# A change to a kernel

A Trainium2 kernel in Tile. Each change is traced through the code before it is run; then its result is given, and at the end why.

## The inputs

From the reference program:

~~~python
D_MODEL = 1024
BATCH = 1
SEQ = 2048
DEPTH = 1
DEC_BATCH = 8
DEC_SEQ = 4
PAST_LEN = 2048
PAGE_SIZE = 128
ATT_HEAD_DIM = 64
ATT_HEADS = (D_MODEL // 2) // ATT_HEAD_DIM
ATT_KV_HEADS = ATT_HEADS // 4
ATT_GROUP = ATT_HEADS // ATT_KV_HEADS
ATT_WIDTH = ATT_HEADS * ATT_HEAD_DIM
WINDOW = 128
NUM_BUCKETS = 32
MAX_DISTANCE = 128
HG_KEY = 128
HG_VAL = 128
HG_HEADS = (D_MODEL // 2) // HG_VAL
HG_WIDTH = HG_HEADS * HG_VAL
HG_FDIM = HG_HEADS * HG_KEY
HG_CHUNK = 64
MIX_WIDTH = ATT_WIDTH + HG_WIDTH
D_FF = ((8 * D_MODEL // 3 + 127) // 128) * 128
CONV_W = 3
RMS_EPS = 1e-6
SPLITS = (ATT_WIDTH, ATT_KV_HEADS * ATT_HEAD_DIM, ATT_KV_HEADS * ATT_HEAD_DIM,
          HG_FDIM, HG_FDIM, HG_WIDTH, HG_WIDTH)
PROJ_WIDTH = sum(SPLITS)
SPLIT_IDX = [sum(SPLITS[:i + 1]) for i in range(len(SPLITS) - 1)]
kernel_name = 'hymba_swa_sink_hgrn2_convffn_step'
_first_inputs = setup_inputs
_narrow_inputs = setup_inputs
~~~

The reference program's inputs, by name, type and shape:

~~~text
x_prompt: float32 [1, 2048, 1024]
x_sample: float32 [8, 4, 1024]
cache_k_win: float32 [1, 8, 128, 2, 64]
cache_v_win: float32 [1, 8, 128, 2, 64]
state_hgrn: float32 [1, 8, 4, 128, 128]
state_conv: float32 [1, 8, 2, 2816]
norm1_g: float32 [1, 1024]
w_in: float32 [1, 1024, 2816]
attn_sinks: float32 [1, 8]
rel_bias: float32 [32, 8]
lb_gamma: float32 [2, 512]
attn_out_g: float32 [1, 512]
hg_out_g: float32 [1, 512]
w_out: float32 [1, 1024, 1024]
norm2_g: float32 [1, 1024]
w_ffn_in: float32 [1, 1024, 5632]
conv_w: float32 [1, 3, 2816]
conv_b: float32 [1, 2816]
w_ffn_out: float32 [1, 2816, 1024]
final_g: float32 [1024]
~~~

## The kernel

This version passes the check below. Parts that the changes do not touch are left out, as marked.

~~~python
from contextlib import ExitStack
import numpy as np
import concourse.bass as bass
import concourse.tile as tile
from concourse import mybir
from concourse._compat import with_exitstack
F32 = mybir.dt.float32
F32R = mybir.dt.float32r
I32 = mybir.dt.int32
AF = mybir.ActivationFunctionType
ALU = mybir.AluOpType
AX = mybir.AxisListType
P = 128
SEQ = 2048
NS = 32
KT = 8
NH = 4
DFF = 2816
NFF = DFF // P
EPS = 1e-6
# ... lines 21 to 27 stand in the diff
    if _g:
        F_ORDER += [(f"w_fo{_g - 1}", _v, 512) for _v in range(4)]
    F_ORDER += [("w_fi", 4 * _g + 2, 1024), ("w_fi", 4 * _g + 3, 1024)]
F_LAST = [(f"w_fo{NFF // 2 - 1}", _v, 512) for _v in range(4)]
XTRA = 544
TQ = [512, 512, 512, 544]
BLK = [[(0, 512)]] * 3 + [[(0, 272), (272, 272)]]
V_N1, V_N2, V_NF, V_AG, V_HG, V_LB, V_CW, V_CB, V_SK, V_SR = 0, 8, 16, 24, 28, 32, 40, 106, 128, 136
V_N = 137
# ... lines 37 to 40 left out
def hybrid_step(ctx, tc, ins, outs):
# ... lines 42 to 44 left out
    cst = ctx.enter_context(tc.tile_pool(name="cst", bufs=1))
    wp = ctx.enter_context(tc.tile_pool(name="wp", bufs=2))
    xp = ctx.enter_context(tc.tile_pool(name="xp", bufs=1))
    sp = ctx.enter_context(tc.tile_pool(name="sp", bufs=1))
    pg = ctx.enter_context(tc.tile_pool(name="pg", bufs=1, space=bass.MemoryType.PSUM))
    pm = ctx.enter_context(tc.tile_pool(name="pm", bufs=1, space=bass.MemoryType.PSUM))
    dp = ctx.enter_context(tc.tile_pool(name="dp", bufs=1, space=bass.MemoryType.DRAM))
    NX, NA, NB, NL = 48, 8, 7, 4
    NRAW, NPAIR = 2, 3
    def xx(shape, name, dt=F32):
        return xp.tile(shape, dt, tag="xx", name=name, bufs=NX)
    def ta(shape, name, dt=F32):
        return xp.tile(shape, dt, tag="ta", name=name, bufs=NA)
    def tb(shape, name, dt=F32):
        return xp.tile(shape, dt, tag="tb", name=name, bufs=NB)
    def ld(shape, name, dt=F32):
        return xp.tile(shape, dt, tag="ld", name=name, bufs=NL)
# ... lines 62 to 72 stand in the diff
    def hilo(src, hi, lo):
        act(hi, src, AF.Copy)
        dve.tensor_tensor(out=lo, in0=src, in1=hi.bitcast(F32), op=ALU.subtract)
    order = []
    for half in range(2):
        for q in (2 * half, 2 * half + 1):
            order += [("w_in", u, 1024) for u in A_ORDER]
        for q in (2 * half, 2 * half + 1):
            order += [("w_out", u, 1024) for u in range(KT)]
        order += F_ORDER + F_LAST * (1 + half)
    wtiles = {}
# ... lines 84 to 139 stand in the diff
            n += 1
            for x in names:
                step(x)
        if n > 1:
            drained.append((names, n))
    drained = []
    vec = cst.tile([P, V_N], F32, tag="vec", name="vec")
# ... lines 147 to 149 left out
    ident = con[:, C_ID:C_ID + P]
# ... lines 151 to 155 left out
    def rms_rstd(acc, q, dim, name, pcs=None):
        r = tb([P, TQ[q]], f"rs_{name}")
        for o, n in (BLK[q] if pcs is None else pcs):
            ps = mbank([P, n], f"ss_{name}")
            nc.tensor.matmul(ps, lhsT=ones, rhs=acc[:, o:o + n], start=True, stop=True)
            act(r[:, o:o + n], ps, AF.Ln, scale=1.0 / dim, bias=epsc)
# ... lines 162 to 197 stand in the diff
    def load_x(q, k, alloc=ld):
        t = alloc([P, TQ[q]], f"xr{q}_{k}_")
        nc.sync.dma_start(t, ins[f"x{q}"][:, k, :])
        return t
    def norm1_sum(q):
# ... lines 203 to 213 stand in the diff
    lanes["n"].append(norm1(0))
    drain("n")
    xraw.clear()
    lmask = cst.tile([P, 64 * 7 + P], I32, tag="lmask", name="lmask")
    nc.sync.dma_start(lmask, ins["lmask"])
    one_b = xx([32, 392], "one_b")
    nc.sync.dma_start(one_b, ins["one_b"])
    msk_b = xx([8, 384], "msk_b")
    nc.sync.dma_start(msk_b, ins["msk_b"])
# ... lines 223 to 245 stand in the diff
        for z in range(2):
            nc.sync.dma_start(sel[z], ins["sel"][:, 4 * z:4 * z + 4, :])
        sps = mbank([P, 132], "sps")
        for h in range(8):
            nc.tensor.matmul(sps, lhsT=sel[h // 4][:, h % 4, :], rhs=bias[h // 2][0:4, h % 2, 0:132],
# ... lines 251 to 283 left out
    cst_s = cst.tile([P, NFF, 8, 2], F32, tag="cst_s", name="cst_s")
    nc.sync.dma_start(cst_s, ins["conv_s"])
    kprev = [None]
# ... lines 287 to 299 stand in the diff
        st = {}
        st["k"] = kh, kl = xx([P, T], f"kh{q}", F32R), xx([P, T], f"kl{q}", F32R)
        vt = st["vt"] = xx([P, T], f"vt{q}")
        st["kraw"] = sp.tile([P, P + NS], F32, tag="kraw", name="kraw", bufs=1) if q == 3 else None
        for u in range(6):
            if u == 2:
                drain("a")
                qo = st["qo"] = xp.tile([P, 4, T], F32, tag="qo", name=f"qo{q}", bufs=1)
            w = take("w_in", u, P)
            for o, n, ps in prod(q, "w_in", u, w, xn[q], "ga"):
                if u == 0:
                    hi, lo = kh[:, o:o + n], kl[:, o:o + n]
# ... lines 312 to 323 left out
    def attention(q, st):
        (kh, kl), vt, qo = st["k"], st["vt"], st["qo"]
        kj = kprev[0]
        vp = []
        def pad_v(j):
# ... lines 329 to 335 stand in the diff
            vp.append(v)
        if kj is not None:
            for t, s in zip(kj, (kh, kl)):
# ... lines 339 to 348 left out
        def scores(j, kv):
            has = not (q == 0 and j == 0)
            nk = 256 if has else P
            if j == 0:
                kc = kj if has else (kh[:, 0:P], kl[:, 0:P])
            else:
                kc = (kh[:, (j - 1) * P:(j + 1) * P], kl[:, (j - 1) * P:(j + 1) * P])
            vb = [vlast if j == 0 else vp[j - 1], vp[j]] if has else [vp[j]]
# ... lines 357 to 362 stand in the diff
                for c2 in range(2):
                    c = 2 * hp + c2
                    for i, (a, b) in enumerate(((qh, kc[0]), (qh, kc[1]), (ql, kc[0]))):
                        nc.tensor.matmul(sps_[:, c2, :], lhsT=a[r, c, :], rhs=b[r, :],
# ... lines 367 to 435 stand in the diff
                dve.tensor_copy(t[:, 0:P], s[:, 384:512].bitcast(F32))
# ... lines 437 to 443 stand in the diff
            attention_sample(qo, st["kraw"], vt, bias_s)
            yield
# ... lines 446 to 451 stand in the diff
        for c in range(4):
            t = xx([P, TQ[q]], f"mix{q}_{c}")
# ... lines 454 to 459 stand in the diff
        nc.sync.dma_start(outs["nks"], kraw[:, P:P + NS])
        nc.sync.dma_start(outs["nvs"], vt[:, 512:544])
        qbd = xx([P, 8, 4, 2, 4], "qbd")
        dve.memset(qbd, 0.0)
        for kv in range(2):
# ... lines 465 to 477 left out
        vs = xx([NS, P], "vs")
        act(vs, vps, AF.Copy)
        ops = obank([P, 8, 4, 2, 4], "opss")
        for z in range(2):
            sps_ = sbank([P, 160], "spss")
            for b in range(4):
                lq = qbd[:, 4 * z + b].rearrange("p t v c -> p (t v c)")
                nc.tensor.matmul(sps_[32 * b:32 * b + 32, 0:P], lhsT=lq, rhs=ck[z][:, b, :], start=True, stop=True)
                nc.tensor.matmul(sps_[32 * b:32 * b + 32, P:160], lhsT=lq, rhs=kraw[:, P:P + NS], start=True, stop=True)
            p_ = xx([P, 160], "pps")
            dve.tensor_tensor(out=p_, in0=sps_, in1=bias_s[:, z, :], op=ALU.add)
            mx = small([P, 1], "mxs")
            sink = vec[:, V_SR:V_SR + 1]
            dve.tensor_reduce(out=mx, in_=p_, axis=AX.X, op=ALU.max)
            dve.tensor_tensor(out=mx, in0=mx, in1=sink, op=ALU.max)
            ngm = small([P, 1], "ngms")
            dve.tensor_scalar(out=ngm, in0=mx, scalar1=-1.0, scalar2=None, op0=ALU.mult)
            es = small([P, 1], "ess")
            den = small([P, 1], "dens")
            dve.tensor_tensor(out=es, in0=sink, in1=mx, op=ALU.subtract)
            act(es, es, AF.Exp)
            act(p_, p_, AF.Exp, bias=ngm, accum_out=den)
            dve.tensor_tensor(out=den, in0=den, in1=es, op=ALU.add)
            dve.reciprocal(den, den)
            dve.tensor_scalar(out=p_, in0=p_, scalar1=den, scalar2=None, op0=ALU.mult)
            t1 = mbank([P, P], "t1")
# ... lines 504 to 514 left out
        for kv in range(2):
# ... lines 516 to 518 left out
    def val_proj(q):
        xh, xl = xn[q]
        vh = [xx([P, 512], f"vh{q}{j}") for j in range(4)]
        if q == 3:
            vh.append(xx([NS, 512], "vhs"))
        for g in range(2):
            ws = [take("w_in", 6 + 2 * g + kh, 256, kh == 0) for kh in range(2)]
            for j, v in enumerate(vh):
# ... lines 527 to 529 left out
                gemm(ps, [(xh[k][:, c], xl[k][:, c], ws[k // 4][0][:, k % 4, :], ws[k // 4][1][:, k % 4, :])
                          for k in range(KT)])
                act(v[:, 256 * g:256 * g + 256], ps, AF.Copy)
                if j == len(vh) - 1:
# ... lines 534 to 566 stand in the diff
        T = TQ[q]
# ... lines 568 to 574 stand in the diff
        dve.tensor_tensor(out=qf, in0=qf, in1=qs[:, 1:T:2], op=ALU.mult)
        kk = sg
        dve.tensor_scalar(out=kk, in0=sg, scalar1=nml, scalar2=oml, op0=ALU.mult, op1=ALU.add)
        qfs = None
        if q == 3:
# ... lines 580 to 586 stand in the diff
            e = ta([P, 512], "lev")
            ev, cv_, qv, kv_ = bview(e, b), bview(cb, b), bview(qs, b), bview(kk, b)
            n = 512 // (2 * b)
            dve.tensor_tensor(out=ev, in0=cv_, in1=cv_[:, :, 0:1, b - 1:b].to_broadcast([P, n, 2, b]), op=ALU.subtract)
            act(ev[:, :, 1, :], ev[:, :, 1, :], AF.Exp)
            act(ev[:, :, 0, :], ev[:, :, 0, :], AF.Exp, scale=-1.0)
            lev[b] = e
        def level2(b):
            ev, qv, kv_ = bview(lev[b], b), bview(qs, b), bview(kk, b)
            dve.tensor_tensor(out=ev[:, :, 1, :], in0=ev[:, :, 1, :], in1=qv[:, :, 1, :], op=ALU.mult)
            dve.tensor_tensor(out=ev[:, :, 0, :], in0=ev[:, :, 0, :], in1=kv_[:, :, 0, :], op=ALU.mult)
        def pairs(b):
            ps = mbank([P, 4, 64], "lps")
            for c in range(4):
                if b == 1:
                    l, r = kk[:, c * P:(c + 1) * P], qf[:, c * 64:c * 64 + 64]
                else:
                    l = lev[b][:, c * P:(c + 1) * P]
                    r = bview(l, b, P)[:, :, 1, :]
                nc.tensor.matmul(ps[:, c, :], lhsT=l, rhs=r, start=True, stop=True)
            li = LEVELS.index(b) if b > 1 else 6
            m = lmask[:, 64 * li:64 * li + 64].rearrange("p (n b) -> p n b", b=b)
            dve.copy_predicated(out=A.rearrange("p c (n two b) -> p c n two b", two=2, b=b)[:, :, :, 1, :],
                                mask=m.unsqueeze(1).to_broadcast([P, 4, 64 // b, b]),
# ... lines 611 to 638 stand in the diff
            cs8 = cb[:, 512:544].rearrange("p (b t) -> p b t", t=4)
            dve.tensor_tensor(out=ke[:, 512:544].rearrange("p (b t) -> p b t", t=4),
                              in0=cs8[:, :, 3:4].to_broadcast([P, 8, 4]), in1=cs8, op=ALU.subtract)
        act(ke, ke, AF.Exp)
        ebl = small([P, 12], "ebl")
        act(ebl[:, 0:4], cb4[:, :, P - 1], AF.Exp)
        if q == 3:
            act(ebl[:, 4:12], cs8[:, :, 3], AF.Exp)
        lvs = None
        if q == 3:
            lvs = small([P, NS], "levs", 1)
            ev, cv_ = bview(lvs, 2, NS), bview(cb[:, 512:544], 2, NS)
# ... lines 651 to 668 stand in the diff
        for c in range(4):
            nc.tensor.matmul(ups[:, c, :], lhsT=kt[:, c, :], rhs=vh[c][:, hv], start=True, stop=True)
        ss = [state[h]]
        sm = ta([P, 3, P], "smid")
# ... lines 673 to 682 left out
        ops = obank([P, 4, P], "oph")
        for c in range(4):
            nc.tensor.matmul(ops[:, c, :], lhsT=vh[c][:, hv], rhs=A[:, c, :], start=True, stop=ss[c] is None)
            if ss[c] is not None:
                nc.tensor.matmul(ops[:, c, :], lhsT=ss[c], rhs=qe[:, c * P:(c + 1) * P], start=False, stop=True)
        osq = tb([P, T], "osq")
        act(osq[:, :512], ops.rearrange("p c t -> p (c t)"), AF.Square)
# ... lines 690 to 708 stand in the diff
        act(ev[:, :, 1, :], ev[:, :, 1, :], AF.Exp)
        act(ev[:, :, 0, :], ev[:, :, 0, :], AF.Exp, scale=-1.0)
        dve.tensor_tensor(out=ev[:, :, 1, :], in0=ev[:, :, 1, :], in1=bview(qs[:, w], 2, NS)[:, :, 1, :], op=ALU.mult)
        dve.tensor_tensor(out=ev[:, :, 0, :], in0=ev[:, :, 0, :], in1=bview(kk[:, w], 2, NS)[:, :, 0, :], op=ALU.mult)
        ps = mbank([NS, 64], "lpss")
        nc.tensor.matmul(ps[:, 0:16], lhsT=e, rhs=ev[:, :, 1, :], start=True, stop=True)
        nc.tensor.matmul(ps[:, 16:32], lhsT=kk[:, w], rhs=qfs, start=True, stop=True)
        nc.tensor.matmul(ps[:, 32:64], lhsT=kk[:, w], rhs=qs[:, w], start=True, stop=True)
        A = small([NS, NS], "amats", 1)
        dve.memset(A, 0.0)
        dve.copy_predicated(out=bview(A, 2, NS)[:, :, 1, :], mask=lmask[0:NS, 320:336].rearrange("p (n b) -> p n b", b=2),
# ... lines 720 to 729 stand in the diff
        for z in range(2):
            nc.sync.dma_start(s0[z], ins["st"][:, h, 4 * z:4 * z + 4, :])
            for b in range(4):
                bb = 4 * z + b
                nc.tensor.matmul(ops_s[:, 4 * bb:4 * bb + 4], lhsT=s0[z][:, b, :],
                                 rhs=qe[:, 512 + 4 * bb:516 + 4 * bb], start=False, stop=(bb == 7))
        for z in range(2):
            vm = ta([NS, 4, P], "vm")
            dve.tensor_tensor(out=vm, in0=vs[:, hv].unsqueeze(1).to_broadcast([NS, 4, P]),
                              in1=bm[:, 4 * z:4 * z + 4].unsqueeze(2).to_broadcast([NS, 4, P]), op=ALU.mult)
            ups = mbank([P, 4, P], "upss")
            nc.tensor.matmul(ups.rearrange("p b v -> p (b v)"), lhsT=kt, rhs=vm.rearrange("p b v -> p (b v)"),
                             start=True, stop=True)
            for b in range(4):
                dve.scalar_tensor_tensor(out=s0[z][:, b, :], in0=s0[z][:, b, :], scalar=ebl[:, 4 + 4 * z + b:5 + 4 * z + b],
                                         in1=ups[:, b, :], op0=ALU.mult, op1=ALU.add)
            nc.sync.dma_start(outs["nss"][:, h, 4 * z:4 * z + 4, :], s0[z])
        return ops_s
    bm = cst.tile([NS, 8], F32, tag="bm", name="bm")
# ... lines 749 to 784 stand in the diff
    def norm2(q):
        x2[q] = ([], [])
        return norm_hilo(q, "n2", x1[q].__getitem__, KT, V_N2, 1024, x2[q])
    def ffn_in(qs, gi, gj, j):
# ... lines 789 to 793 left out
        yt = xp.tile([P, 4, TQ[qs[1]]], F32R, tag="qo", name=f"yq{j}", bufs=1) if gj == 1 else None
        for qi, q in enumerate(qs):
            if len(x2[q][0]) < KT:
                drain("n")
            T = TQ[q]
# ... lines 799 to 820 left out
            if gj == 0:
                hi, lo = ta([P, T], "fyh", F32R), ta([P, T], "fyl", F32R)
            else:
                hi, lo = yt[:, 2 * qi, :T], yt[:, 2 * qi + 1, :T]
# ... lines 825 to 832 left out
    fi = [0]
    def ffn_out(qs, gi, ys, sums=False):
        G = len(ys)
        for v in range(4):
            wh, wl = take(f"w_fo{gi}", v, 256)
            for qi, q in enumerate(qs):
                for u2 in range(2):
# ... lines 840 to 846 stand in the diff
                        dve.tensor_tensor(out=t, in0=t, in1=ps, op=ALU.add)
                    if sums:
                        accs["nf", q] = add_square(accs.get(("nf", q)), x1[q][2 * v + u2], "nf")
            done()
# ... lines 851 to 857 stand in the diff
                                     op0=ALU.mult, op1=ALU.mult)
            nc.sync.dma_start(outs[f"y{q}"][:, k, :], x[k])
# ... lines 860 to 867 stand in the diff
        qa, qb = 2 * half, 2 * half + 1
# ... lines 869 to 881 stand in the diff
        pend = None
        last = NFF // 2 - 1
        for gi in range(last + 1):
            ys = [ffn_in(qs, gi, 0, 2 * gi)]
# ... lines 886 to 890 left out
            pend = (gi, ys)
        if half == 0:
            drain("n")
            lanes["n"].append(norm1(2))
            ffn_out(qs, *pend, sums=True)
            drain("n")
# ... lines 897 to 901 left out
    drain("n")
    nc.sync.dma_start(outs["ncp"], ctail)
    nc.sync.dma_start(outs["ncs"], cst_s)
    if drained:
        print("drained", drained)
def _buckets(n):
    n = np.maximum(n, 0)
    nf = np.maximum(n, 1).astype(np.float32)
# ... lines 910 to 940 left out
    return con, lm, onehot.astype(np.float32), msk, sel, bm, np.ascontiguousarray(np.eye(P, dtype=np.float32)[::-1])
# ... lines 942 to 944 left out
def _layout(i):
# ... lines 946 to 951 left out
    qa = [np.concatenate([w[:, 64 * c:64 * c + 64], w[:, 256 + 64 * c:320 + 64 * c]], 1) for c in range(4)]
# ... lines 953 to 957 left out
    for h in range(4):
        units.append(_tile_k(fh[:, P * h:P * h + P]))
        units.append(_tile_k(qh[:, P * h:P * h + P]))
    for h in range(4):
        units.append(_tile_k(gh[:, P * h:P * h + P]))
# ... lines 963 to 969 stand in the diff
    for j in range(NFF):
        units.append(_tile_k(wf[:, P * j:P * j + P]))
        units.append(_tile_k(wf[:, DFF + P * j:DFF + P * j + P]))
# ... lines 973 to 980 left out
    sink = i["attn_sinks"][0]
# ... lines 982 to 1004 left out
def _unlayout(o):
    y = np.concatenate([o[f"y{q}"] for q in range(4)], 2).transpose(2, 1, 0).reshape(SEQ + NS, 1024)
    def kv(t):
# ... lines 1008 to 1031 left out
    return tuple(np.ascontiguousarray(t, dtype=np.float32) for t in res)
~~~

## The check

Each version is built for the chip and then run in the instruction-level simulator with its race detector on. The run must end, and the outputs must be finite and agree with the reference within bounds. A version can fail by a data race, a semaphore race, a deadlock, NaN or inf, wrong values, a read of memory that it has not written, or a refusal by the build. The simulator fills memory that was never written with NaN and refuses most reads of bytes that still belong to an earlier tile. Tile gives a tile its slot at its first write; tiles of one tag take their slots in the order in which the code first writes them, while other ready work may be reordered; a deadlock over slots is found when the kernel is built. The race detector takes semaphore waits and drains, with what follows from them, as order. Queue order serves between TensorE's matmuls and transposes, except in the row-tile case below; on another engine it does not order a compute instruction's write after an earlier compute instruction's read, whatever the distance. It also counts as data races, when nothing orders them, two engines on one PSUM bank and 32-partition quadrant, reads included; two matmuls from different row tiles of one tiling mode into one bank and quadrant; and two Pool instructions in which different Q7 cores both read or both write the same 16 partitions, the cores being counted from each operand's start partition. A wait on an engine's compute instruction covers its earlier compute instructions. Most reads of SBUF or PSUM bytes last written under another tensor's name are refused, padding included.

## Change 1, to the kernel above

~~~diff
--- before.py
+++ after.py
@@ -21,7 +21,8 @@
 NEG = -1.0e30
 LEVELS = (64, 32, 16, 8, 4, 2)
 GROUPS = (2,) * 11
-A_ORDER = (6, 7, 8, 9, 10, 11, 0, 1, 2, 3, 4, 5, 12, 13, 18, 19, 14, 15, 20, 21, 16, 17)
+A_ORDER = (6, 7, 8, 9, 10, 11, 12, 13, 0, 1, 2, 3, 4, 5, 14, 15, 16, 17, 18, 19, 20, 21)
+MIX_ORDER = (4, 5, 0, 1, 2, 3, 6, 7)
 F_ORDER = []
 for _g in range(NFF // 2):
     F_ORDER += [("w_fi", 4 * _g, 1024), ("w_fi", 4 * _g + 1, 1024)]
@@ -62,11 +63,11 @@
     def gbank(shape, name):
         return pg.tile(shape, F32, tag="g", name=name, bufs=2)
     def sbank(shape, name):
-        return pm.tile(shape, F32, tag="s", name=name, bufs=2)
+        return mbank(shape, name)
     def obank(shape, name):
         return pm.tile(shape, F32, tag="o", name=name, bufs=2)
     def mbank(shape, name):
-        return pm.tile(shape, F32, tag="m", name=name, bufs=2)
+        return pm.tile(shape, F32, tag="m", name=name, bufs=4)
     ctx.enter_context(tc.manual_schedule(engines=ENG))
     def small(shape, name, bufs=4):
         return sp.tile(shape, F32, tag="s_" + name, name=name, bufs=bufs)
@@ -84,56 +85,75 @@
     raws = {}
     wnext = {"load": 0, "split": 0, "take": 0, "done": 0}
     def load_weights(upto):
-        while wnext["load"] < min(upto, wnext["split"] + NRAW, len(order)):
+        while wnext["load"] < min(upto, wnext["split"] - len(halves) + NRAW, len(order)):
             i = wnext["load"]
             name, u, n = order[i]
             raws[i] = wp.tile([P, 1024], F32, tag="raw", name=f"wr{i}", bufs=NRAW)
             nc.sync.dma_start(raws[i][:, :n], ins[name][u])
             wnext["load"] += 1
+    def split_lo():
+        while halves:
+            raw, hi, lo = halves.pop(0)
+            dve.tensor_tensor(out=lo, in0=raw, in1=hi.bitcast(F32), op=ALU.subtract)
     def prefetch(upto):
         load_weights(len(order))
         while wnext["split"] < min(upto, wnext["done"] + NPAIR, len(order)):
             i = wnext["split"]
             n = order[i][2]
+            if i not in raws:
+                split_lo()
+                load_weights(len(order))
             hi = wp.tile([P, 1024], F32R, tag="hl", name=f"wh{i}", bufs=2 * NPAIR)
             lo = wp.tile([P, 1024], F32R, tag="hl", name=f"wl{i}", bufs=2 * NPAIR)
-            hilo(raws.pop(i)[:, :n], hi[:, :n], lo[:, :n])
+            raw = raws.pop(i)
+            act(hi[:, :n], raw[:, :n], AF.Copy)
+            halves.append((raw[:, :n], hi[:, :n], lo[:, :n]))
             wtiles[i] = (hi, lo)
             wnext["split"] += 1
-            load_weights(len(order))
+        load_weights(len(order))
+    halves = []
     def take(name, u, width, first=True):
         i = wnext["take"]
         assert order[i][:2] == (name, u), (order[i], name, u)
         if first:
             wnext["done"] = i
         prefetch(i + 1)
+        if i == wnext["split"] - 1:
+            split_lo()
         wnext["take"] += 1
         n = order[i][2]
         return tuple(t[:, :n].rearrange("p (k f) -> p k f", f=width) for t in wtiles.pop(i))
     def done():
         wnext["done"] = wnext["take"]
-    def gemm(out, terms):
+    def gemm(out, terms, pause=None):
         n = 3 * len(terms)
         i = 0
         for wh, wl, xh, xl in terms:
             for a, b in ((wh, xh), (wh, xl), (wl, xh)):
                 nc.tensor.matmul(out, lhsT=a, rhs=b, start=(i == 0), stop=(i == n - 1))
                 i += 1
+                if pause is not None and 2 * i == n:
+                    pause()
     lanes = {"a": [], "h": [], "n": []}
     width = {"a": 1, "h": 2, "n": 1}
     def step(lane):
         for g in lanes[lane][:width[lane]]:
             if next(g, "end") == "end":
                 lanes[lane].remove(g)
-    rate = {"a": 1.0, "h": 1.0, "n": 2.0}
+    rate = {"a": 1.0, "h": 1.0, "n": 1.0}
     credit = {"a": 0.0, "h": 0.0, "n": 0.0}
-    def tick():
-        prefetch(wnext["take"] + 2)
-        for lane in ("a", "h", "n"):
+    def advance(*names):
+        for lane in names:
             credit[lane] += rate[lane]
             while credit[lane] >= 1.0:
                 credit[lane] -= 1.0
                 step(lane)
+    def pause():
+        split_lo()
+        advance("a", "n")
+    def tick():
+        prefetch(wnext["take"] + 2)
+        advance("h", "n")
     def drain(*names):
         n = 0
         while any(lanes[x] for x in names):
@@ -162,36 +182,48 @@
             act(r[:, o:o + n], r[:, o:o + n], AF.Exp, scale=-0.5)
         return r
     def add_square(acc, x, name):
+        t = (xx if acc is None and name not in ("an", "n1 ") else tb)([P, x.shape[1]], f"sq_{name.strip()}")
+        act(t, x, AF.Square)
         if acc is None:
-            acc = (tb if name == "an" else xx)([P, x.shape[1]], f"acc_{name}")
-            act(acc, x, AF.Square)
-        else:
-            t = tb([P, x.shape[1]], f"sq_{name}")
-            act(t, x, AF.Square)
-            dve.tensor_tensor(out=acc, in0=acc, in1=t, op=ALU.add)
+            return [t]
+        sum_squares(acc)
+        acc.append(t)
         return acc
+    def sum_squares(acc):
+        if len(acc) > 1:
+            t = acc.pop()
+            dve.tensor_tensor(out=acc[0], in0=acc[0], in1=t, op=ALU.add)
+        return acc[0]
     accs = {}
-    def squares(q, key, get, n, per=2):
+    def squares(q, key, get, n, per=2, name=None):
         acc = None
         for k in range(n):
-            acc = add_square(acc, get(k), key)
+            acc = add_square(acc, get(k), name or key)
             if k % per == per - 1 and k < n - 1:
                 yield
-        accs[key, q] = acc
-        yield
-    def norm_hilo(q, key, get, n, goff, dim, dst, per=2):
-        r = rms_rstd(accs.pop((key, q)), q, dim, f"{key}{q}")
-        yield
-        for k in range(n):
-            h = tb([P, TQ[q]], f"h_{key}{q}")
-            dve.scalar_tensor_tensor(out=h, in0=get(k), scalar=vec[:, goff + k:goff + k + 1], in1=r,
-                                     op0=ALU.mult, op1=ALU.mult)
-            hi = xx([P, TQ[q]], f"hi_{key}{q}_{k}_", F32R)
-            lo = xx([P, TQ[q]], f"lo_{key}{q}_{k}_", F32R)
-            hilo(h, hi, lo)
-            dst[0].append(hi)
-            dst[1].append(lo)
-            if k % per == per - 1:
+            accs[key, q] = acc
+        sum_squares(acc)
+        yield
+    def norm_hilo(q, key, get, n, goff, dim, dst, per=2, inplace=False):
+        r = rms_rstd(sum_squares(accs.pop((key, q))), q, dim, f"{key}{q}")
+        yield
+        pend = None
+        for k in range(n + 1):
+            if k < n:
+                x = get(k)
+                h = x if inplace else tb([P, TQ[q]], f"h_{key}{q}")
+                dve.scalar_tensor_tensor(out=h, in0=x, scalar=vec[:, goff + k:goff + k + 1], in1=r,
+                                         op0=ALU.mult, op1=ALU.mult)
+                hi = xx([P, TQ[q]], f"hi_{key}{q}_{k}_", F32R)
+                act(hi, h, AF.Copy)
+            if pend is not None:
+                h0, hi0 = pend
+                lo = xx([P, TQ[q]], f"lo_{key}{q}_{k - 1}_", F32R)
+                dve.tensor_tensor(out=lo, in0=h0, in1=hi0.bitcast(F32), op=ALU.subtract)
+                dst[0].append(hi0)
+                dst[1].append(lo)
+            pend = (h, hi)
+            if k % per == per - 1 and k < n - 1:
                 yield
     xn = {}
     xraw = {}
@@ -203,11 +235,11 @@
         if q == 0:
             xraw[0] = [load_x(q, k, xx) for k in range(KT)]
             return squares(q, "n1", xraw[0].__getitem__, KT)
-        return squares(q, "n1", lambda k: load_x(q, k), KT)
+        return squares(q, "n1", lambda k: load_x(q, k), KT, name="n1 " if q == 2 else "n1")
     def norm1(q):
         xn[q] = ([], [])
         get = xraw[q].__getitem__ if q == 0 else lambda k: load_x(q, k)
-        return norm_hilo(q, "n1", get, KT, V_N1, 1024, xn[q])
+        return norm_hilo(q, "n1", get, KT, V_N1, 1024, xn[q], inplace=True)
     lanes["n"].append(norm1_sum(0))
     prefetch(2)
     drain("n")
@@ -223,23 +255,30 @@
     anti = xx([P, P], "anti")
     nc.sync.dma_start(anti, ins["anti"])
     scr = dp.tile([8, 384], F32, tag="scr", name="scr")
-    rps = mbank([8, 384], "rps")
-    nc.tensor.matmul(rps, lhsT=one_b[:, 384:392], rhs=one_b[:, :384], start=True, stop=True)
-    rsb = xx([8, 384], "rsb")
-    dve.tensor_tensor(out=rsb, in0=rps, in1=msk_b, op=ALU.add)
-    nc.sync.dma_start(scr, rsb)
     bias = []
-    for h2 in range(4):
-        hk = xx([P, 2, 256], "hk")
-        s0 = scr[0:1, 0:256]
-        nc.sync.dma_start(hk, bass.AP(tensor=s0.tensor, offset=s0.offset + 2 * h2 * 384,
-                                      ap=[[1, P], [384, 2], [1, 256]]))
-        bps = mbank([P, 2, 256], "bps")
-        nc.tensor.matmul(bps.rearrange("p a b -> p (a b)"), lhsT=anti, rhs=hk.rearrange("p a b -> p (a b)"),
-                         start=True, stop=True)
-        bt = cst.tile([P, 2, 256], F32, tag=f"bias{h2}", name=f"bias{h2}")
-        dve.tensor_copy(bt, bps)
-        bias.append(bt)
+    def build_bias():
+        rps = mbank([8, 384], "rps")
+        nc.tensor.matmul(rps, lhsT=one_b[:, 384:392], rhs=one_b[:, :384], start=True, stop=True)
+        rsb = xx([8, 384], "rsb")
+        dve.tensor_tensor(out=rsb, in0=rps, in1=msk_b, op=ALU.add)
+        nc.sync.dma_start(scr, rsb)
+        hks = []
+        for h2 in range(4):
+            hk = xx([P, 2, 256], "hk")
+            s0 = scr[0:1, 0:256]
+            nc.sync.dma_start(hk, bass.AP(tensor=s0.tensor, offset=s0.offset + 2 * h2 * 384,
+                                          ap=[[1, P], [384, 2], [1, 256]]))
+            hks.append(hk)
+        yield
+        yield
+        for h2 in range(4):
+            bps = mbank([P, 2, 256], "bps")
+            nc.tensor.matmul(bps.rearrange("p a b -> p (a b)"), lhsT=anti, rhs=hks[h2].rearrange("p a b -> p (a b)"),
+                             start=True, stop=True)
+            bt = cst.tile([P, 2, 256], F32, tag=f"bias{h2}", name=f"bias{h2}")
+            dve.tensor_copy(bt, bps)
+            bias.append(bt)
+            yield
     def bias_sample():
         bias_s = xx([P, 2, 160], "bias_s")
         sel = [ld([4, 4, P], "sel") for _ in range(2)]
@@ -287,13 +326,15 @@
     vprev = [None]
     state = [None] * NH
     mixt = {}
+    ready = set()
     vhs = {}
     gates = {}
-    def prod(q, name, u, w, src, pname):
+    def prod(q, name, u, w, src, pname, hook=pause):
         xh, xl = src
         for o, n in BLK[q]:
             ps = gbank([P, n], pname)
-            gemm(ps, [(w[0][:, k, :], w[1][:, k, :], xh[k][:, o:o + n], xl[k][:, o:o + n]) for k in range(KT)])
+            gemm(ps, [(w[0][:, k, :], w[1][:, k, :], xh[k][:, o:o + n], xl[k][:, o:o + n]) for k in range(KT)],
+                 hook if o == 0 else None)
             yield o, n, ps
     def att_proj(q):
         T = TQ[q]
@@ -329,7 +370,7 @@
             vtp = mbank([P, P], "vtp")
             nc.tensor.transpose(vtp, vt[:, j * P:(j + 1) * P], ident)
             v = xx([P, 8, 64], "vpad", F32R)
-            dve.memset(v.bitcast(F32), 0.0)
+            nc.gpsimd.memset(v.bitcast(F32), 0.0)
             src = vtp.rearrange("p (a d) -> p a d", a=2)
             act(v[:, 0:4:3, :], src, AF.Copy)
             dve.tensor_tensor(out=v[:, 4:8:3, :], in0=src, in1=v[:, 0:4:3, :].bitcast(F32), op=ALU.subtract)
@@ -357,6 +398,10 @@
             qh, ql = qhl[j]
             r = slice(64 * kv, 64 * kv + 64)
             mx = small([P, 4], "mx")
+            ngm = small([P, 4], "ngm")
+            den = small([P, 4], "den")
+            es = small([P, 4], "es")
+            sink = vec[:, V_SK + 4 * kv:V_SK + 4 * kv + 4]
             pt = []
             for hp in range(2):
                 sps_ = sbank([P, 2, nk], "sps")
@@ -367,69 +412,72 @@
                                          start=(i == 0), stop=(i == 2))
                 p_ = ta([P, 2, nk], "pp")
                 h0 = 4 * kv + 2 * hp
-                dve.tensor_tensor(out=p_, in0=sps_, in1=bias[h0 // 2][:, :, 256 - nk:256], op=ALU.add)
-                dve.tensor_reduce(out=mx[:, 2 * hp:2 * hp + 2], in_=p_, axis=AX.X, op=ALU.max)
+                for c2 in range(2):
+                    c = 2 * hp + c2
+                    dve.tensor_tensor_reduce(out=p_[:, c2, :], in0=sps_[:, c2, :],
+                                             in1=bias[h0 // 2][:, c2, 256 - nk:256], scale=1.0,
+                                             scalar=sink[:, c:c + 1], op0=ALU.add, op1=ALU.max,
+                                             accum_out=mx[:, c:c + 1])
                 pt.append(p_)
-            sink = vec[:, V_SK + 4 * kv:V_SK + 4 * kv + 4]
-            ngm = small([P, 4], "ngm")
-            dve.tensor_tensor(out=mx, in0=mx, in1=sink, op=ALU.max)
             dve.tensor_scalar(out=ngm, in0=mx, scalar1=-1.0, scalar2=None, op0=ALU.mult)
-            den = small([P, 4], "den")
-            es = small([P, 4], "es")
             dve.tensor_tensor(out=es, in0=sink, in1=mx, op=ALU.subtract)
             act(es, es, AF.Exp)
             for c in range(4):
                 act(pt[c // 2][:, c % 2, :], pt[c // 2][:, c % 2, :], AF.Exp, bias=ngm[:, c:c + 1],
                     accum_out=den[:, c:c + 1])
+            return j, kv, pt, vb, nk, den, es
+        def scale(u):
+            j, kv, pt, vb, nk, den, es = u
             dve.tensor_tensor(out=den, in0=den, in1=es, op=ALU.add)
             dve.reciprocal(den, den)
             for c in range(4):
                 dve.tensor_scalar(out=pt[c // 2][:, c % 2, :], in0=pt[c // 2][:, c % 2, :],
                                   scalar1=den[:, c:c + 1], scalar2=None, op0=ALU.mult)
             return j, kv, pt, vb, nk
-        def flip(u):
+        opsd = {}
+        def flip(u, kb):
             j, kv, pt, vb, nk = u
-            ts = []
-            for kb in range(nk // P):
-                tp = mbank([P, 4, P], "tp")
-                for c in range(4):
-                    nc.tensor.transpose(tp[:, c, :], pt[c // 2][:, c % 2, kb * P:(kb + 1) * P], ident)
-                th = tb([P, 4, P], "th", F32R)
-                tl = tb([P, 4, P], "tl", F32R)
-                act(th, tp, AF.Copy)
-                dve.tensor_tensor(out=tl, in0=tp, in1=th.bitcast(F32), op=ALU.subtract)
-                ts.append((th, tl))
-            return u + (ts,)
-        opsd = {}
-        def values(u):
-            j, kv, pt, vb, nk, ts = u
-            if kv == 0:
+            tp = mbank([P, 4, P], "tp")
+            for c in range(4):
+                nc.tensor.transpose(tp[:, c, :], pt[c // 2][:, c % 2, kb * P:(kb + 1) * P], ident)
+            th = tb([P, 4, P], "th", F32R)
+            tl = tb([P, 4, P], "tl", F32R)
+            act(th, tp, AF.Copy)
+            dve.tensor_tensor(out=tl, in0=tp, in1=th.bitcast(F32), op=ALU.subtract)
+            return u, kb, th, tl
+        def values(f):
+            (j, kv, pt, vb, nk), kb, th, tl = f
+            last = nk // P - 1
+            if kv == 0 and kb == 0:
                 opsd[j] = obank([P, 4, P], "ops")
             ops = opsd[j].rearrange("p a d -> p (a d)")
-            for kb, (th, tl) in enumerate(ts):
-                vf = vb[kb].rearrange("p a d -> p (a d)")
-                vh, vl = vf[:, P * kv:P * kv + P], vf[:, 256 + P * kv:256 + P * kv + P]
-                for i, (a, b) in enumerate(((vh, th), (vh, tl), (vl, th))):
-                    nc.tensor.matmul(ops, lhsT=a, rhs=b.rearrange("p a d -> p (a d)"),
-                                     start=(kv == 0 and kb == 0 and i == 0),
-                                     stop=(kv == 1 and kb == len(ts) - 1 and i == 2))
-            if kv == 1:
-                act(qo[:, :, j * P:(j + 1) * P], opsd[j], AF.Copy)
+            vf = vb[kb].rearrange("p a d -> p (a d)")
+            vh, vl = vf[:, P * kv:P * kv + P], vf[:, 256 + P * kv:256 + P * kv + P]
+            for i, (a, b) in enumerate(((vh, th), (vh, tl), (vl, th))):
+                nc.tensor.matmul(ops, lhsT=a, rhs=b.rearrange("p a d -> p (a d)"),
+                                 start=(kv == 0 and kb == 0 and i == 0), stop=(kv == 1 and kb == last and i == 2))
+            if kv == 1 and kb == last:
+                act(qo[:, :, j * P:(j + 1) * P], opsd.pop(j), AF.Copy)
         prev = None
+        pend = None
         for j in range(4):
             for kv in range(2):
+                if pend is not None:
+                    values(pend)
                 if prev is not None:
-                    prev = flip(prev)
+                    pend = flip(prev, 0)
                 cur = scores(j, kv)
                 yield
-                if prev is not None:
-                    values(prev)
+                if pend is not None:
+                    values(pend)
+                    pend = flip(prev, 1) if prev[4] > P else None
+                prev = scale(cur)
                 if kv == 1 and j < 3:
                     split_q(j + 1)
                     pad_v(j + 1)
-                prev = cur
                 yield
-        prev = flip(prev)
+        values(pend)
+        pend = flip(prev, 0)
         if q < 3:
             kprev[0] = tuple(sp.tile([P, 256], F32R, tag="kj", name=f"kj{q}", bufs=2) for _ in range(2))
             for t, s in zip(kprev[0], (kh, kl)):
@@ -437,7 +485,10 @@
             vprev[0] = sp.tile([P, 8, 64], F32R, tag="vlast", name="vlast", bufs=1)
             dve.tensor_copy(vprev[0], vp[3].bitcast(F32))
         yield
-        values(prev)
+        values(pend)
+        pend = flip(prev, 1)
+        yield
+        values(pend)
         yield
         if q == 3:
             bias_s = bias_sample()
@@ -446,6 +497,7 @@
         acc = None
         for c in range(4):
             acc = add_square(acc, qo[:, c, :], "an")
+        acc = sum_squares(acc)
         yield
         r = rms_rstd(acc, q, 512, f"an{q}")
         yield
@@ -454,6 +506,7 @@
             dve.scalar_tensor_tensor(out=t, in0=qo[:, c, :], scalar=vec[:, V_AG + c:V_AG + c + 1], in1=r,
                                      op0=ALU.mult, op1=ALU.mult)
             mixt[q, c] = t
+            ready.add((q, c))
     def attention_sample(qo, kraw, vt, bias_s):
         nc.sync.dma_start(outs["nkp"], kraw[:, 0:P])
         nc.sync.dma_start(outs["nvp"], vt[:, 384:512])
@@ -534,33 +587,48 @@
                     done()
                 if j % 2 == 1:
                     tick()
+                else:
+                    pause()
         vhs[q] = vh
     def bview(t, b, w=512):
         return t[:, :w].rearrange("p (n two b) -> p n two b", two=2, b=b)
-    def fq_proj(q, h):
+    def head_proj(q, h):
         T = TQ[q]
         sg = xx([P, T], "sg")
         qs = xx([P, T], "qs")
         w = take("w_in", 10 + 2 * h, P)
         for o, n, ps in prod(q, "w_in", 0, w, xn[q], "gf"):
-            act(sg[:, o:o + n], ps, AF.Sigmoid)
+            act(sg[:, o:o + n], ps, AF.Copy)
         done()
         tick()
         w = take("w_in", 11 + 2 * h, P)
         for o, n, ps in prod(q, "w_in", 0, w, xn[q], "gq"):
             act(qs[:, o:o + n], ps, AF.Sigmoid)
+            if o == 0:
+                act(sg, sg, AF.Sigmoid)
             dve.tensor_tensor(out=qs[:, o:o + n], in0=ps, in1=qs[:, o:o + n], op=ALU.mult)
         lanes["h"].append(hgrn(q, h, sg, qs))
         done()
         tick()
+    def gated(q, h, get):
+        if (q, 4 + h) in mixt:
+            t = mixt[q, 4 + h]
+            g = tb([P, TQ[q]], f"gt{q}")
+            get(g)
+            dve.tensor_tensor(out=t, in0=t, in1=g, op=ALU.mult)
+            ready.add((q, 4 + h))
+        else:
+            t = mixt[q, 4 + h] = xx([P, TQ[q]], f"mix{q}_{4 + h}")
+            get(t)
     def gate_proj(q, h):
         w = take("w_in", 18 + h, P)
-        t = xx([P, TQ[q]], f"mix{q}_{4 + h}")
-        for o, n, ps in prod(q, "w_in", 0, w, xn[q], "gg"):
-            act(t[:, o:o + n], ps, AF.Sigmoid)
-            dve.scalar_tensor_tensor(out=t[:, o:o + n], in0=ps, scalar=vec[:, V_HG + h:V_HG + h + 1],
-                                     in1=t[:, o:o + n], op0=ALU.mult, op1=ALU.mult)
-        mixt[q, 4 + h] = t
+        def get(g):
+            for o, n, ps in prod(q, "w_in", 0, w, xn[q], "gg"):
+                act(g[:, o:o + n], ps, AF.Sigmoid)
+                dve.scalar_tensor_tensor(out=g[:, o:o + n], in0=ps, scalar=vec[:, V_HG + h:V_HG + h + 1],
+                                         in1=g[:, o:o + n], op0=ALU.mult, op1=ALU.mult)
+        gated(q, h, get)
+        nc.scalar.preload_act_table_set("natural_log_exp_and_others")
         done()
         tick()
     def hgrn(q, h, sg, qs):
@@ -568,7 +636,9 @@
         vh = vhs[q]
         lbc, oml, nml = lbt[:, 0, h:h + 1], lbt[:, 1, h:h + 1], lbt[:, 2, h:h + 1]
         cb = xx([P, T], "cb")
+        nc.scalar.preload_act_table_set("natural_log_exp_and_others")
         act(cb, sg, AF.Ln, scale=oml, bias=lbc)
+        yield
         dve.tensor_tensor_scan(out=cb, data0=reset[:, :T], data1=cb, initial=0.0, op0=ALU.mult, op1=ALU.add)
         qf = tb([P, T // 2], "qf")
         dve.tensor_scalar(out=qf, in0=sg[:, 1:T:2], scalar1=oml, scalar2=lbc, op0=ALU.mult, op1=ALU.add)
@@ -580,7 +650,7 @@
             qfs = small([P, 16], "qfs", 2)
             dve.tensor_copy(qfs, qf[:, 256:272])
         A = xx([P, 4, P], "amat")
-        dve.memset(A, 0.0)
+        nc.gpsimd.memset(A, 0.0)
         yield
         lev = {}
         def level(b):
@@ -611,28 +681,17 @@
                                 data=ps.rearrange("p c (n b) -> p c n b", b=b))
         pairs(1)
         level(64)
-        level(32)
-        level2(64)
-        level2(32)
-        yield
-        pairs(64)
-        pairs(32)
-        level(16)
-        level(8)
-        level2(16)
-        level2(8)
-        yield
-        pairs(16)
-        pairs(8)
-        level(4)
-        level(2)
-        level2(4)
+        yield
+        for b in LEVELS[1:]:
+            if b < 32:
+                pairs(4 * b)
+            level2(2 * b)
+            level(b)
+            yield
+        pairs(4)
         level2(2)
-        yield
-        pairs(4)
-        pairs(2)
         cb4 = cb[:, :512].rearrange("p (c t) -> p c t", t=P)
-        ke = xx([P, T], "ke")
+        ke = ta([P, T], "ke")
         dve.tensor_tensor(out=ke[:, :512].rearrange("p (c t) -> p c t", t=P), in0=cb4[:, :, P - 1:P].to_broadcast([P, 4, P]),
                           in1=cb4, op=ALU.subtract)
         if q == 3:
@@ -651,18 +710,26 @@
             dve.tensor_tensor(out=ev, in0=cv_, in1=cv_[:, :, 0:1, 1:2].to_broadcast([P, 8, 2, 2]), op=ALU.subtract)
         qe = cb
         act(qe, cb, AF.Exp)
+        yield
+        pairs(2)
         dve.tensor_tensor(out=ke, in0=ke, in1=kk, op=ALU.mult)
         dve.tensor_tensor(out=qe, in0=qe, in1=qs, op=ALU.mult)
-        yield
         ps = mbank([P, 4, P], "lps0")
         for c in range(4):
             nc.tensor.matmul(ps[:, c, :], lhsT=kk[:, c * P:(c + 1) * P], rhs=qs[:, c * P:(c + 1) * P], start=True, stop=True)
         dve.copy_predicated(out=A, mask=lmask[:, 448:448 + P].unsqueeze(1).to_broadcast([P, 4, P]), data=ps)
+        yield
         ktp = mbank([P, 4, P], "ktp")
         for c in range(4):
             nc.tensor.transpose(ktp[:, c, :], ke[:, c * P:(c + 1) * P], ident)
         kt = tb([P, 4, P], "kt")
         act(kt, ktp, AF.Copy)
+        kts = None
+        if q == 3:
+            ktp = mbank([NS, P], "ktps")
+            nc.tensor.transpose(ktp, ke[:, 512:544], ident)
+            kts = ta([NS, P], "kts")
+            act(kts, ktp, AF.Copy)
         yield
         ups = mbank([P, 4, P], "ups")
         hv = slice(h * P, (h + 1) * P)
@@ -690,19 +757,18 @@
         pcs = [(0, 512)]
         if q == 3:
             nc.sync.dma_start(outs["nsp"][:, h, :], state[h])
-            ops_s = hgrn_sample(h, kk, qs, qfs, lvs, ke, qe, ebl, vh[4])
+            ops_s = hgrn_sample(h, kk, qs, qfs, lvs, kts, qe, ebl, vh[4])
             act(osq[:, 512:544], ops_s, AF.Square)
             pcs.append((512, NS))
         yield
         r = rms_rstd(osq, q, 128, f"hn{q}{h}", pcs)
-        dve.tensor_tensor(out=r[:, :512], in0=ops.rearrange("p c t -> p (c t)"), in1=r[:, :512], op=ALU.mult)
-        if q == 3:
-            dve.tensor_tensor(out=r[:, 512:544], in0=ops_s, in1=r[:, 512:544], op=ALU.mult)
-        while (q, 4 + h) not in mixt:
-            yield
-        t = mixt[q, 4 + h]
-        dve.tensor_tensor(out=t, in0=t, in1=r, op=ALU.mult)
-    def hgrn_sample(h, kk, qs, qfs, e, ke, qe, ebl, vs):
+        yield
+        def get(t):
+            dve.tensor_tensor(out=t[:, :512], in0=ops.rearrange("p c t -> p (c t)"), in1=r[:, :512], op=ALU.mult)
+            if q == 3:
+                dve.tensor_tensor(out=t[:, 512:544], in0=ops_s, in1=r[:, 512:544], op=ALU.mult)
+        gated(q, h, get)
+    def hgrn_sample(h, kk, qs, qfs, e, kt, qe, ebl, vs):
         w = slice(512, 544)
         hv = slice(h * P, (h + 1) * P)
         ev = bview(e, 2, NS)
@@ -720,10 +786,6 @@
                             data=ps[:, 0:16].rearrange("p (n b) -> p n b", b=2))
         dve.copy_predicated(out=A[:, 1:NS:2], mask=lmask[0:NS, 384:400], data=ps[:, 16:32])
         dve.copy_predicated(out=A, mask=lmask[0:NS, 448:480], data=ps[:, 32:64])
-        ktp = mbank([NS, P], "ktps")
-        nc.tensor.transpose(ktp, ke[:, w], ident)
-        kt = ta([NS, P], "kts")
-        act(kt, ktp, AF.Copy)
         s0 = [ld([P, 4, P], "s0") for _ in range(2)]
         ops_s = sbank([P, NS], "ophs")
         nc.tensor.matmul(ops_s, lhsT=vs[:, hv], rhs=A, start=True, stop=False)
@@ -749,36 +811,49 @@
     nc.sync.dma_start(bm, ins["bm"])
     def mixer(q, ahead=None):
         val_proj(q)
-        fq_proj(q, 0)
+        if q == 0:
+            lanes["n"].append(build_bias())
+        head_proj(q, 0)
+        head_proj(q, 1)
         att_proj(q)
-        fq_proj(q, 1)
-        gate_proj(q, 0)
-        gate_proj(q, 1)
         if ahead is not None:
             lanes["n"].append(norm1_sum(ahead))
-        fq_proj(q, 2)
-        gate_proj(q, 2)
-        gate_proj(q, 3)
-        fq_proj(q, 3)
+        head_proj(q, 2)
+        head_proj(q, 3)
+        for h in range(NH):
+            gate_proj(q, h)
     x1 = {}
+    mhl = {}
+    def split_mix(q):
+        mh, ml = mhl[q] = ([], [])
+        pend = None
+        for k in MIX_ORDER + (None,):
+            if k is not None:
+                t = mixt.pop((q, k))
+                mh.append(xx([P, TQ[q]], f"mh{q}{k}", F32R))
+                act(mh[-1], t, AF.Copy)
+            if pend is not None:
+                t0, h0 = pend
+                ml.append(xx([P, TQ[q]], f"ml{q}", F32R))
+                dve.tensor_tensor(out=ml[-1], in0=t0, in1=h0.bitcast(F32), op=ALU.subtract)
+            pend = (t, mh[-1])
+            if len(ml) % 2 == 1:
+                yield
     def mixer_out(q):
         t = []
-        mh, ml = [], []
-        for k in range(KT):
-            mh.append(xx([P, TQ[q]], f"mh{q}{k}", F32R))
-            ml.append(xx([P, TQ[q]], f"ml{q}{k}", F32R))
-            hilo(mixt.pop((q, k)), mh[k], ml[k])
         acc = None
         for u in range(KT):
             xr = ld([P, TQ[q]], f"xo{q}_{u}")
             nc.sync.dma_start(xr, ins[f"x{q}"][:, u, :])
             t.append(xx([P, TQ[q]], f"x1_{q}{u}"))
             w = take("w_out", u, P)
-            for o, n, ps in prod(q, "w_out", u, w, (mh, ml), "go"):
+            for o, n, ps in prod(q, "w_out", u, w, mhl[q], "go"):
                 dve.tensor_tensor(out=t[u][:, o:o + n], in0=xr[:, o:o + n], in1=ps, op=ALU.add)
             acc = add_square(acc, t[u], "n2")
             done()
             tick()
+        sum_squares(acc)
+        del mhl[q]
         x1[q] = t
         accs["n2", q] = acc
     x2 = {}
@@ -840,7 +915,7 @@
                     f = slice(u2 * P, u2 * P + P)
                     for o, n in BLK[q]:
                         fi[0] += 1
-                        ps = (sbank, obank, mbank)[fi[0] % 3]([P, n], "fpo")
+                        ps = (mbank, mbank, obank)[fi[0] % 3]([P, n], "fpo")
                         gemm(ps, [(wh[:, j, f], wl[:, j, f], ys[j][qi][0][:, o:o + n], ys[j][qi][1][:, o:o + n])
                                   for j in range(G)])
                         t = x1[q][2 * v + u2][:, o:o + n]
@@ -851,7 +926,7 @@
             tick()
     def final(q):
         x = x1[q]
-        r = rms_rstd(accs.pop(("nf", q)), q, 1024, f"fin{q}")
+        r = rms_rstd(sum_squares(accs.pop(("nf", q))), q, 1024, f"fin{q}")
         yield
         for k in range(KT):
             dve.scalar_tensor_tensor(out=x[k], in0=x[k], scalar=vec[:, V_NF + k:V_NF + k + 1], in1=r,
@@ -860,8 +935,14 @@
             if k % 2 == 1:
                 yield
     def apart(*gens):
+        gens = list(gens)
         while gens:
             gens = [g for g in gens if next(g, "end") != "end"]
+            step("a")
+            step("h")
+    def until(q):
+        while any((q, k) not in ready for k in range(KT)):
+            drained.append("mix")
             step("a")
             step("h")
     for half in range(2):
@@ -869,13 +950,13 @@
         mixer(qa, qb)
         apart(norm1(qb))
         mixer(qb)
-        while any((qa, k) not in mixt for k in range(KT)):
-            drained.append("mix")
-            step("a")
-            step("h")
+        until(qa)
+        apart(split_mix(qa))
         mixer_out(qa)
         lanes["n"].append(norm2(qa))
-        drain("a", "h", "n")
+        until(qb)
+        drain("n")
+        apart(split_mix(qb))
         mixer_out(qb)
         lanes["n"].append(norm2(qb))
         qs = (qa, qb)
@@ -963,7 +1044,8 @@
     a["w_in"] = np.stack(units)
     wo = i["w_out"][0]
     rows = [np.concatenate([wo[64 * c:64 * c + 64], wo[256 + 64 * c:320 + 64 * c]], 0) for c in range(4)]
-    wo = np.concatenate(rows + [wo[512:]], 0)
+    rows += [wo[512 + P * h:640 + P * h] for h in range(4)]
+    wo = np.concatenate([rows[k] for k in MIX_ORDER], 0)
     a["w_out"] = np.stack([_tile_k(wo[:, P * u:P * u + P]) for u in range(KT)])
     wf = i["w_ffn_in"][0]
     units = []
~~~

### Trace

1. The hunks in order.
   - `A_ORDER` is permuted and `MIX_ORDER` is new.
   - PSUM tag "s" is folded into "m" with 4 bufs.
   - `load_weights`/`prefetch`/`take` gain a deferred low half (`halves`, `split_lo`), touching tags "raw" (2) and "hl" (6). `gemm` gets `pause`. `tick` no longer steps lane "a".
   - `add_square` becomes a list with `sum_squares`, and `norm_hilo` is pipelined, optionally in place.
   - `build_bias` becomes a generator. `prod` gets a hook. The vpad and `A` memsets move to gpsimd.
   - `scores` uses `tensor_tensor_reduce`. `scale`, `flip` and `values` are re-staged.
   - `ready`, `gated`, `head_proj` and the new gate order come in. The `hgrn` levels are re-staged, `ke` moves to tag "ta", and `kts` is made earlier.
   - `split_mix`/`mhl`, new banks in `ffn_out`, `apart`/`until`, and the host rows of `w_out` close the diff.

2. Do the takes follow `A_ORDER`? `val_proj` takes 6, 7, 8, 9; `head_proj` 0 and 1 take 10 to 13; `att_proj` takes 0 to 5; heads 2 and 3 take 14 to 17; the gates take 18 to 21. That equals the new tuple, so the assert in `take` holds.

3. Does the mix order match the weights? `split_mix` appends in `MIX_ORDER`, and the host builds `np.concatenate([rows[k] for k in MIX_ORDER], 0)` with rows 4 to 7 as `wo[512 + P * h:640 + P * h]`. Each piece has 128 rows, so slot k of `mhl` meets its own rows. In the generator, the `None` trip makes the eighth `ml`. It closes.

4. PSUM banks: before 2+2+2+2, after g 2 + o 2 + m 4 = 8. The eight 2 KiB banks per partition are filled and not exceeded.

5. `norm_hilo` runs k = 0..8. Trip 0 makes hi0; trip 1 makes hi1 and lo0; trip 8 makes lo7 only from `pend`. `dst` receives 8 pairs. In place, x7 stays intact until lo7 reads it. It closes.

6. Attention comes later, so the list is full by then.

7. Now the deferred low half. `prefetch` writes only `act(hi[:, :n], raw[:, :n], AF.Copy)` and appends to `halves`. The low tile is first written by `split_lo`, which is called in `pause`, in `prefetch` only under `if i not in raws:`, and in `take` only under `if i == wnext["split"] - 1:`. Can a unit be used while its entry is still in `halves`?

   Start: `prefetch(2)` loads 0 and 1 and splits both his, so `halves` = {0,1}. `take` of 0 sees split-1 = 1 and does nothing. `take` of 1 matches and flushes. The gemm comes after both, so it is safe.

8. `val_proj` with four j, base 0. At j=1 `tick` calls `prefetch(4)`, capped at done+3 = 3, so unit 2 enters. At j=2 `pause` flushes it. At j=3 done = 2 and unit 3 enters. For g=1, `take(3)` flushes. j=1 adds unit 4, j=2 flushes, and j=3 adds unit 5. `head_proj` takes 4 (lo written), and its mid-gemm `pause` flushes 5. `done`, then `tick`, adds 6. The steady state holds exactly {i+1} when i is taken, and the pause inside i's gemm clears it. This chain depends on one pause per unit.

9. Which users have no pause? `ffn_out` calls `gemm(ps, [... for j in range(G)])` with no hook, so `pause is not None` is false. Its loop over v is `take`, gemms, `done()`, `tick()`; `tick` calls `prefetch` and `advance("h", "n")`, neither flushing by itself.

   Let T be the unit of v=0. After the preceding `tick` split is T+2. Take the case where T+1 is pending: `halves` = {T+1}.
   - v=0: `take(T)`: split-1 = T+1, no flush. T is used.
   - `done()` sets done to T+1. `tick` calls `prefetch(T+3)`. `load_weights` allows up to split - len(halves) + NRAW = T+2-1+2 = T+3, so raw T+2 is loaded. `i not in raws` is false, so there is no `split_lo`. Hi of T+2 is copied and `halves` = {T+1, T+2}.
   - v=1: `take(T+1)`: `prefetch(T+2)` has nothing to split; the test asks T+1 == T+2, false. The tuple returned contains `lo` of T+1, never written.
   - gemm: the third matmul `(wl, xh)` reads it.

10. Could the omitted `ffn_in` lines leave T+1 already flushed? Then the tick after v=0 gives `halves` = {T+2}. `take(T+1)` is sound. The next tick allows loads to T+3-1+2 = T+4, so T+3 is in `raws` and joins: {T+2, T+3}. `take(T+2)` compares with T+3 and does not flush. The fault only moves one v later. If both T and T+1 were pending, it would be at v=0. With four v per call, it is met under each of these states.

11. A second place, independent of the FFN, is `val_proj(3)`, with five j. At g=1, base b, split reaches b+5 at the j=1 tick and j=2 flushes. The j=3 tick is capped at done+3 = b+5, and j=4 gives `done()` then `pause()`. `head_proj(3, 0)` takes b+4. Its tick calls `prefetch(b+7)` with done = b+5; raws b+5 and b+6 are loaded, since the bound is b+5-0+2. Both his are copied and `halves` holds two. `take(b+5)` sees split-1 = b+6 and skips. `prod` pauses only at 12 of 24 matmuls, while matmul 3 already reads lo. This is the same fault, later in the run.

12. What does the machine meet? The write of that `lo` is emitted only afterwards, at the next `i not in raws` or `pause`. Tile orders accesses as traced, so the write cannot be an earlier producer for this read. The tile has had no first write, hence no slot of its own in "hl"; its bytes are unwritten or a former `wh`/`wl`.

13. Remaining places, briefly. `ready` is set by whichever of gate and `hgrn` comes second, and `until` waits for it. `gated` from `hgrn` writes all 512, or 544, columns. The gpsimd memsets target SBUF, which Pool can write. `sps` per-column max starts from the sink, matching the removed max. No earlier fault was found.

14. Weighing. Steps 9 and 10 are certain on every schedule, since they depend on trace order alone, and they fall in the first half's `ffn_out`, before step 11. The expected report is a read of a weight low-half tile before anything wrote it. A builder refusal for the same cause is the lesser possibility.

Verdict before the run: it reads memory that it has not written, or goes out of bounds (chance of passing: 4 in 100).

### Result

The version deadlocked.

~~~text
DeadlockException: Deadlock detected!
Tile xo2_0_14242 (needed by I-14243, InstDMACopy from kernel.py::847) is waiting for a slot of tag 'ld' of pool 'xp' (bufs=4); all of that tag's slots are held by s0_13762, s0_13763, s0_13996, s0_13997.
Tile wr192_13627 (needed by I-13628, InstDMACopy from kernel.py::92) is waiting for a slot of tag 'raw' of pool 'wp' (bufs=2); all of that tag's slots are held by wr190_13376, wr191_13493.
Tile levs_13524 (needed by I-13525, InstTensorTensor from kernel.py::710) is waiting for a slot of tag 's_levs' of pool 'sp' (bufs=1); all of that tag's slots are held by levs_13265.
Tile lps_13643 (needed by I-13644, InstMatmult from kernel.py::676) is waiting for a slot of tag 'm' of pool 'pm' (bufs=4); all of that tag's slots are held by sps_13558, sps_13568, tp_13545, ups_13632.
If the tiles on a line above must be live at the same time, raise bufs= for their tag or give some of them another tag.
  line 1109, in kernel: with tile.TileContext(nc) as tc:
~~~

## Trying a fix

The root is the third line: `levs_13524` waits, at its first write on VectorE, for the single `s_levs` slot of `levs_13265`. The re-staged `hgrn` writes `lvs` in the segment with `qe`; `hgrn_sample` reads it at least three segments later. `head_proj` starts the next head two ticks behind, so its `lvs` comes first: 13265, 13524, then the older head's `s0_13762`. VectorE stops ahead of the older head's own products on `ev`. The score banks, `ups_13632`, `raw` and `ld` likely pile up behind that. Lane "h" has width 2, so two slots suffice, and the change's staging stays. A hidden fault is mended too: steps 9 and 11 hold, as `take` can return a `lo` still in `halves`. Its test must ask whether unit i is pending.

~~~diff
--- before.py
+++ after.py
@@ -119,5 +119,5 @@
             wnext["done"] = i
         prefetch(i + 1)
-        if i == wnext["split"] - 1:
+        if wnext["split"] - len(halves) <= i:
             split_lo()
         wnext["take"] += 1
@@ -706,5 +706,5 @@
         lvs = None
         if q == 3:
-            lvs = small([P, NS], "levs", 1)
+            lvs = small([P, NS], "levs", 2)
             ev, cv_ = bview(lvs, 2, NS), bview(cb[:, 512:544], 2, NS)
             dve.tensor_tensor(out=ev, in0=cv_, in1=cv_[:, :, 0:1, 1:2].to_broadcast([P, 8, 2, 2]), op=ALU.subtract)
~~~

Two `levs` slots match the two heads in flight, for 128 more bytes of data per partition. `halves` always holds the last units split, so the new test flushes exactly when unit i is pending, and each `lo` precedes its matmul. The risk is a further slot shortage in q = 3: `kts`, `smid`, `vm`, `ke` and four `pp` tiles can fill the eight `ta` slots, and `ops_s` now holds an `m` bank across yields. That leaves the outcome near even. Chance of passing: 58 in 100.

The patched version passed the check.

The run confirms that with two `levs` slots and the new test in `take` the build ends and the outputs agree; the patched version was not run on a chip. It cures the fault for the check and gives up no part of the change, only 128 bytes per partition, and some low halves may be written earlier. No run tested the `take` hunk alone, so its need is not proven. That the `ld`, `raw` and `m` waits follow from this one stays an inference.

## Why change 1 failed

The check gives the deciding rule: a tile takes its slot at its first write, and tiles of one tag are first written in code order. With `bufs=1`, the next head's write must therefore wait for the last use of the former.

Before the change, the printed yields between the write of `lvs` and its use in `hgrn_sample` were two, and the heads entered at least four ticks apart. That distance protected the single slot.

On a chip. The build stops while the instructions are being ordered, so no program exists and nothing reaches a chip.

The trace in hindsight. Step 13 went wrong: "No earlier fault was found". No step visited `lvs = small([P, NS], "levs", 1)`, and step 1 listed the re-staged `hgrn` levels without following the lifetime of any small tag. The three yields printed from `act(qe, cb, AF.Exp)` to `ups`, set against the two ticks between the appends of heads 0 and 1, or of heads 2 and 3, and the width of 2, show the overlap.

Step 14 therefore ranked wrongly: a deadlock over slots is found in the build, before any read in the simulator. It also expected the read to be reported, but the message names no `hl` tile.

The late `split_lo` of steps 9 to 11 follows from the printed code, but no run showed it. In the patched version the test `if wnext["split"] - len(halves) <= i:` writes a taken unit's low half first, so that fault is absent there.

To carry over. When a change moves yields or call order in interleaved generators, count for each tag how many of its tiles can be between first write and last use at once, and compare that with its `bufs`. Too few slots deadlock when the write that waits stands, in its engine's order, ahead of work that the last use of the older tile needs.
